# A change to a kernel

A Trainium2 kernel in Tile. Each change is traced through the code before it is run; then its result is given, and at the end why.

## The inputs

From the reference program:

~~~python
D_MODEL = 2048
BATCH = 1
SEQ = 256
DEPTH = 2
CHUNK = 64
LEFT_CHUNKS = 8
BAND = (LEFT_CHUNKS + 1) * CHUNK
MAX_REL = 128
N_MEM = 256
MIX_WIDTH = D_MODEL
A_WIDTH = MIX_WIDTH // 2
A_HEADS = 8
A_HEAD_DIM = A_WIDTH // A_HEADS
B_WIDTH = MIX_WIDTH // 4
B_HEADS = 4
B_DV = B_WIDTH // B_HEADS
B_DK = B_DV // 2
B_KEY_WIDTH = B_HEADS * B_DK
GATE_RANK = 16
GATE_TAU = 16.0
M_WIDTH = MIX_WIDTH // 4
M_HEADS = 4
M_HEAD_DIM = M_WIDTH // M_HEADS
IN_SPLITS = (A_WIDTH, A_WIDTH, A_WIDTH, A_WIDTH,
             B_KEY_WIDTH, B_KEY_WIDTH, B_WIDTH, B_WIDTH, GATE_RANK,
             M_WIDTH, M_WIDTH)
IN_WIDTH = sum(IN_SPLITS)
VALUE_SPLITS = (2, 6)
DEEPNORM_ALPHA = (2.0 * DEPTH) ** 0.25
DEEPNORM_BETA = (8.0 * DEPTH) ** -0.25
LN_EPS = 1e-5
RMS_EPS = 1e-6
NEG_INF = -1e30
kernel_name = "hybrid_chunk_attn_gla_mem_deepnorm"
_drawn_inputs = setup_inputs
def setup_inputs(seed: int = 0) -> dict:
    key = jax.random.key(seed)
    ks = jax.random.split(key, 12)
    f32 = jnp.float32
    x = jax.random.normal(ks[0], (BATCH, SEQ, D_MODEL), f32)
    mem = jax.random.normal(ks[1], (N_MEM, D_MODEL), f32)[None].repeat(BATCH, axis=0) \
        + 0.1 * jax.random.normal(ks[2], (BATCH, N_MEM, D_MODEL), f32)
    col_scale = jnp.concatenate([
        jnp.full((n,), DEEPNORM_BETA if i in VALUE_SPLITS else 1.0, f32) for i, n in enumerate(IN_SPLITS)])
    w_in = jax.random.normal(ks[3], (DEPTH, D_MODEL, IN_WIDTH), f32) * (D_MODEL ** -0.5) * col_scale
    a_rel_bias = 0.1 * jax.random.normal(ks[4], (DEPTH, A_HEADS, 2 * MAX_REL + 1), f32)
    b_gate_w = jax.random.normal(ks[5], (DEPTH, GATE_RANK, B_KEY_WIDTH), f32) * (GATE_RANK ** -0.5)
    b_gate_b = 0.1 * jax.random.normal(ks[6], (DEPTH, B_KEY_WIDTH), f32)
    b_norm_g = 1.0 + 0.02 * jax.random.normal(ks[7], (DEPTH, B_DV), f32)
    kv_scale = jnp.concatenate([jnp.ones((M_WIDTH,), f32), jnp.full((M_WIDTH,), DEEPNORM_BETA, f32)])
    w_mem_kv = jax.random.normal(ks[8], (DEPTH, D_MODEL, 2 * M_WIDTH), f32) * (D_MODEL ** -0.5) * kv_scale
    w_out = jax.random.normal(ks[9], (DEPTH, MIX_WIDTH, D_MODEL), f32) * (MIX_WIDTH ** -0.5) * DEEPNORM_BETA
    ln_g = 1.0 + 0.02 * jax.random.normal(ks[10], (DEPTH, D_MODEL), f32)
    ln_b = 0.02 * jax.random.normal(ks[11], (DEPTH, D_MODEL), f32)
    return {"x": x, "mem": mem, "w_in": w_in, "a_rel_bias": a_rel_bias, "b_gate_w": b_gate_w,
            "b_gate_b": b_gate_b, "b_norm_g": b_norm_g, "w_mem_kv": w_mem_kv, "w_out": w_out,
            "ln_g": ln_g, "ln_b": ln_b}
def setup_inputs(seed=0):
    import zlib
    import numpy as np
    out = dict(_drawn_inputs(seed))
    spreads = {}
    factors = {'mem': 7.456,
     'a_rel_bias': 8.0,
     'b_gate_w': 3.844,
     'b_gate_b': 8.0,
     'b_norm_g': 8.0,
     'w_mem_kv': 6.515}
    for name, (base, spread) in spreads.items():
        noise = np.random.default_rng([zlib.crc32(name.encode()), seed]).standard_normal(out[name].shape)
        drawn = base * np.exp(spread * noise) if base else spread * noise
        out[name] = __import__('jax').numpy.asarray(drawn.astype(out[name].dtype))
    for name, factor in factors.items():
        out[name] = (out[name] * factor).astype(out[name].dtype)
    return out
~~~

## The kernel

This version passes the check below. Parts that the changes do not touch are left out, as marked.

~~~python
import math
from contextlib import ExitStack
import concourse.bass as bass
import concourse.tile as tile
from concourse import mybir
from concourse._compat import with_exitstack
F32 = mybir.dt.float32
F32R = mybir.dt.float32r
I32 = mybir.dt.int32
U8 = mybir.dt.uint8
AF = mybir.ActivationFunctionType
ALU = mybir.AluOpType
AX = mybir.AxisListType
P = 128
D = 2048
T = 256
L = 2
CH = 64
NEG = -1e30
ALPHA = (2.0 * L) ** 0.25
LN_EPS = 1e-5
RMS_EPS = 1e-6
SCALE = P ** -0.5
LEVELS = (32, 16, 8, 4, 2, 1)
VISITS = ((-1, 0), (1, 2), (3, 4), (5,))
PART_B = "WB" * 12
PART_A = "TW" * 16
QUARTERS = (3, 2)
OUT_B = ("BBBOBOBBKBKBOB", "BBKBKBKBKB")
OUT_A = ("TKTK" + "TO" * 10 + "OOO", "TK" * 4 + "TO" * 4 + "OOOO")
G_MK, G_MV, G_BQK, G_AQ0, G_AK0, G_AQ1, G_AK1, G_MQ, G_BZ, G_AZ0, G_AZ1, G_MZ, G_WO = range(13)
HI_AHEAD, LO_AHEAD, RAWS = 3, 2, 4
SUM_AHEAD, FIRST_SUM_AHEAD = 10, 20
ZEROS = 22
FILL = 5
AHEAD = 4000
class Load:
    def __init__(self, src, shape, home=None, quarter=None):
        self.src, self.shape, self.home, self.quarter = src, shape, home, quarter
        self.raw = self.hi = self.lo = self.room = None
        self.parts = None
        self.plus = None
        self.behind = None
# ... lines 44 to 50 left out
):
    nc = tc.nc
    pe, dve, act, pool, sp = nc.tensor, nc.vector, nc.scalar, nc.gpsimd, nc.sync
    ctx.enter_context(tc.manual_schedule(engines={mybir.EngineType.PE, mybir.EngineType.SP}))
    def enter(name, bufs=1, **kw):
        return ctx.enter_context(tc.tile_pool(name=name, bufs=bufs, **kw))
# ... lines 57 to 60 left out
    hd = enter("hd", 1)
# ... lines 62 to 64 left out
    ps = psp.tile([P, 8, 512], F32, name="ps")
    uid = [0]
    def nm(s):
        uid[0] += 1
        return f"{s}_{uid[0]}"
    def mm(o, l, r, start, stop):
        pe.matmul(o, l, r, start=start, stop=stop, skip_group_check=True)
    def scratch(shape, dtype=F32):
        return sc.tile(shape, dtype, name=nm("sc"), tag="sc")
    def small(shape, tag, bufs=1):
        return sm.tile(shape, F32, name=nm(tag), tag=tag, bufs=bufs)
    def gated():
        return hd.tile([P, 2, T], F32, name=nm("sz"), tag="sz", bufs=2)
    waiting, active, aside, done, now = [], [], [], set(), [0]
    def step(among, e):
        among.remove(e)
        after = next(e[0], None)
        if after is None:
            done.add(e[0])
        else:
            among.append((e[0], now[0] + after))
    def tick():
        now[0] += 1
        for among in (aside, active):
            while among is active and waiting and len(active) < 2:
                active.append((waiting.pop(0), 0))
            for e in [e for e in among if e[1] <= now[0]]:
                step(among, e)
    def beside(gens):
        aside.extend((g, now[0] + 1) for g in gens)
    def finish(gens):
        while not all(g in done for g in gens):
            tick()
    free = [4, 5, 6, 7]
    def banks(n):
        while len(free) < n:
            yield 1
        return [free.pop(0) for _ in range(n)]
    def release(*bs):
        free.extend(bs)
    loads = []
    memq = [[] for _ in range(L)]
    xq = [[] for _ in range(L)]
    diff = [[] for _ in range(L)]
    def plan():
        for l in range(L):
            def keys(p, group=G_MK):
                g = w512[l, group].rearrange("(h q) p n -> q p h n", h=2)
                return Load(g[p // 2, :, :, p % 2 * 512:p % 2 * 512 + 512], (2, 512))
            def add_sums(b11, b12, b21, b22, n, pattern, beside):
                sums = []
                for q in range(len(b11)):
                    for k, d in enumerate(Load(None, (2, n)) for _ in range(4)):
                        d.sum = (q, k)
                        d.parts = [[(0, b11[q]), (1, b12[q])], [(2, b22[q])], [], [(3, b21[q])]][k]
                        sums.append(d)
                left = iter(sums)
                for c in pattern:
                    if c != "T":
                        loads.append(next(beside[c]))
                        continue
                    d = next(left)
                    d.at = len(loads)
                    if d.sum[0] and d.sum[1] < 2:
                        i = d.sum[0] * 4 - 4
                        d.behind = (sums[i + 2].at, sums[i + 1].at) if d.sum[1] == 0 else (sums[i + 3].at, sums[i + 2].at)
                    if d.sum[1] < 2:
                        early.append(d)
                    loads.append(d)
            def group(g, kp, n):
                loads.extend(Load(g[i], (kp, n)) for i in range(16 // kp))
            for p in range(8):
                if p % 2 == 0:
                    loads.append(Load(memT[p // 2], (4, T), "res" if l == 0 else None, (memq[l], p // 2)))
                loads.append(Load(w512[l, G_MV, p], (2, 512)))
                if p:
                    loads.append(keys(p - 1))
            loads.append(keys(7))
            for p in range(8):
                if l == 0 and p < 4:
                    loads.append(Load(xT[p], (4, T), "res", (xq[l], p)))
                if p == 4:
                    break
                loads.append(Load(w512[l, G_BQK, p], (4, 256)))
            stream = iter([Load(w512[l, g, p], (4, 256)) for g in (G_BQK, G_AQ0, G_AK0, G_AQ1) for p in range(8)][4:])
            b11, b12, b21, b22 = ([w388[l, n, 2 * q + k] for q in range(4)] for k, n in ((0, 0), (0, 1), (1, 0), (1, 1)))
            plain = iter([Load(b, (2, 388)) for b in b11 + b22 + b21])
            loads.extend(next(stream if c == "W" else plain) for c in PART_B)
            add_sums(b11, b12, b21, b22, 388, PART_A, dict(W=stream))
            group(w388[l, 2], 2, 388)
            loads.extend(stream)
            group(w388[l, 3], 2, 388)
            for g in (G_AK1, G_MQ, G_BZ, G_AZ0, G_AZ1, G_MZ):
                loads.extend(keys(p, g) if g == G_BZ else Load(w512[l, g, p], (4, 256)) for p in range(8))
            u, kq = [w512[l, G_WO + n] for n in range(2)], QUARTERS[l]
            b11, b12, b21, b22 = ([u[n][2 * q + k] for q in range(kq)] for k, n in ((0, 0), (0, 1), (1, 0), (1, 1)))
            last3 = [w256[l].rearrange("h q p n -> q p h n")[p // 2, :, :, p % 2 * 512:p % 2 * 512 + 512] for p in range(8)]
            plain = iter([Load(b, (2, 512)) for b in b11 + b22 + b21])
            kept = iter([Load(u[n][p], (2, 512)) for n in (1, 0) for p in range(2 * kq, 8)])
            others = iter([Load(w512[l, G_WO + 2, p], (2, 512)) for p in range(8)] +
                          ([] if l == L - 1 else [Load(b, (2, 512)) for b in last3]))
            beside = dict(B=plain, K=kept, O=others)
            loads.extend(next(beside[c]) for c in OUT_B[l])
            add_sums(b11, b12, b21, b22, 512, OUT_A[l], beside)
            if l == L - 1:
                for p, b in enumerate(last3):
                    home = ("asv", "mk", "mv", "qk", "qk")[p - 3] if p >= 3 else None
                    loads.append(Load(b, (2, 512), home))
                    if home:
                        loads[-1].room = p
    def operand():
        return opp.tile([P, 4, 2, T], F32R, name=nm("x"), tag="x")
    terms, rooms, early = [], [], []
    def room(p):
        if p == 3:
            rooms.append(opp.tile([P, 2, 2, 512], F32, name=nm("room"), tag="x"))
        return rooms[0][:, p - 3] if p < 5 else per.tile([P, 2, 512], F32, name=nm("raw"), tag=f"yr{p - 4}")
    def start_load(d):
        kp, n = d.shape
        if d.parts is not None:
            q, k = d.sum
            if q == k == 0:
                terms[:] = [pool_.tile([P, 2, n], F32, name=nm("term"), tag=tag) for pool_, tag in
                            ([(hd, "st"), (hd, "qb"), (hd, "term")] if n == 388 else [(per, "mk0"), (per, "mk1"), (per, "mv0")])] + [None]
            for i, src in d.parts:
                if i == 3:
                    terms[3] = wp.tile([P, kp, n], F32, name=nm("raw"), tag="raw")
# ... lines 192 to 196 left out
        else:
            d.raw = room(d.room) if d.room else wp.tile([P, kp, n], F32, name=nm("raw"), tag="raw")
        sp.dma_start(d.raw, d.src if len(d.src.shape) == 3 else d.src.rearrange("p (k n) -> p k n", k=kp))
    def weight_tiles(d):
        kp, n = d.shape
        if d.home in ("mk", "mv"):
            return [per.tile([P, kp, n], F32R, name=nm("w"), tag=f"{d.home}{i}") for i in range(2)]
        if d.home == "qk":
            return [hd.tile([P, kp, n], F32R, name=nm("w"), tag="qk", bufs=4) for i in range(2)]
        return per.tile([P, 2, kp, n], F32R, name=nm("w"), tag="asv").rearrange("p h k n -> h p k n")
    def high(d):
# ... lines 208 to 213 left out
        else:
            kp, n = d.shape
            d.hi = wp.tile([P, kp, n], F32R, name=nm("wh"), tag="wh", bufs=4)
# ... lines 217 to 220 left out
    def low(d):
        if d.lo is None:
            kp, n = d.shape
            d.lo = wp.tile([P, kp, n], F32R, name=nm("wl"), tag="wl", bufs=3)
        with tc.high_priority(AHEAD):
            in_order(dve.tensor_tensor(d.lo, d.raw, d.hi.bitcast(F32), op=ALU.subtract))
    def behind(instruction):
        tc.keep_in_program_order(instruction)
    def in_order(instruction):
        tc.stamp_issue_order_token(instruction.ins, "weights")
    memory = []
    at = dict(dma=0, hi=0, lo=0, use=0, sum=0)
    def raws(i):
        return sum(1 for d in loads[at["lo"]:i] if ringed(d))
    def ringed(d):
        return d.home != "res" and not d.room and (d.parts is None or d.sum[1] == 3)
# ... lines 237 to 267 left out
    def take():
        while loads[at["use"]].quarter:
            at["use"] += 1
        u = at["use"]
        at["use"] += 1
        advance(u + 1 + HI_AHEAD, u + 1 + LO_AHEAD)
        return loads[u].hi, loads[u].lo
    def zeros(engine, n=512):
        z = wp.tile([P, 2, 512], F32R, name=nm("wh"), tag="wh", bufs=4)[:, 0, :n]
        engine.memset(z.bitcast(F32), 0.0)
        return z
    begun = []
    def later(instruction):
        sync = mybir.DependencyInfo(mybir.DependencyClass.Sync, mybir.DependencyReason.DATA)
        tc.add_manual_dep(instruction.ins, begun[0].name, sync, reason="behind the first weights")
    def begin():
# ... lines 284 to 288 left out
        for w in ws:
            w.raw = wp.tile([P, 2, 512], F32, name=nm("raw"), tag="raw")
            w.hi = wp.tile([P, 2, 512], F32R, name=nm("wh"), tag="wh", bufs=4)
            w.lo = wp.tile([P, 2, 512], F32R, name=nm("wl"), tag="wl", bufs=3)
        one = nc.const_aps.tensor(1.0, [P, 256], mybir.dt.bfloat16)
        whole = slice(None)
        first, second = slice(0, 256), slice(256, 512)
# ... lines 296 to 308 left out
    def stationary(a, w, x, j, start, stop):
        wh, wl = w
        hi, both = x[:, j, 0], x[:, j].rearrange("p h t -> p (h t)")
        for i in range(2):
            mm(ps[:, a + i], wh[:, i * P:(i + 1) * P], both, start, False)
        for i in range(2):
            mm(ps[:, a + i, T:], wl[:, i * P:(i + 1) * P], hi, False, stop)
    def moving(o, t, w, x, j, start, stop):
        wh, wl = w
        ts = slice(t * P, (t + 1) * P)
        mm(o, x[:, j, 0, ts], wh, start, False)
        mm(o, x[:, j, 1, ts], wh, False, False)
        mm(o, x[:, j, 0, ts], wl, False, stop)
    side = [0]
    def pair():
        side[0] = 2 - side[0]
        return side[0]
    def ws_pieces(l, put, after=None, first=None):
        for half in range(2):
            a = pair() if half or first is None else first
            for p in range(4):
                w = take()
                for j in range(4):
                    stationary(a, [v[:, j] for v in w], xq[l][p], j, p == j == 0, p == j == 3)
                if after:
                    after(half, p)
                if p == 3:
                    v = ps[:, a:a + 2].rearrange("p b (h t) -> p b h t", h=2)
                    put(half * 2, v[:, :, 0], v[:, :, 1])
                tick()
                yield
    def run(pieces, n=None):
        for _ in range(n) if n else iter(int, 1):
            if next(pieces, pieces) is pieces:
                return
    def differences(z0, z1, s24, s1, s3):
        a11, a21, a12, a22 = z0[:, :, :P], z0[:, :, P:], z1[:, :, :P], z1[:, :, P:]
        raw = hd.tile([P, 4, 2, P], F32, name=nm("raw"), tag="qb")
        dve.tensor_tensor(raw[:, 0], a22, a21, op=ALU.subtract)
        dve.tensor_tensor(raw[:, 2], a11, raw[:, 0], op=ALU.add)
        dve.tensor_tensor(raw[:, 3], a12, raw[:, 2], op=ALU.subtract)
        dve.tensor_tensor(raw[:, 1], a11, a21, op=ALU.subtract)
        parts(s24[:, 0], s24[:, 1], raw[:, 2:])
        parts(s1[:, 0], s1[:, 1], raw[:, 0])
        parts(s3[:, 0], s3[:, 1], raw[:, 1])
        return [(x[:, 0], x[:, 1]) for x in (s1, s24[:, :, 0], s3, s24[:, :, 1])]
    def x_differences(l, q, z0, z1):
        s24 = per.tile([P, 2, 2, 2, P], F32R, name=nm("s24"), tag=f"yr{q}")
        diff[l].append(differences(z0, z1, s24, *(scratch([P, 2, 2, P], F32R) for _ in range(2))))
    def quarter(o, a, start, stop):
        wh, wl = take()
        for kk in range(2):
            ah, al = (x[:, kk] for x in a)
            mm(o, ah, wh[:, kk], start and kk == 0, False)
            mm(o, al, wh[:, kk], False, False)
            mm(o, ah, wl[:, kk], False, stop and kk == 1)
    def block(x, t, k):
        v = x[:, k * 2:k * 2 + 2, :, t * P:(t + 1) * P]
        return v[:, :, 0], v[:, :, 1]
    def plain_products(l, asv, n1, n2):
        for q in range(4):
            quarter(ps[:, 7, :388], block(xq[l][q], 0, 0), q == 0, False)
            if q == 3:
                act.copy(asv[:, 1, n1], ps[:, 7, :388])
            tick()
            yield
        for q in range(4):
            quarter(ps[:, 6, :388], diff[l][q][3], q == 0, q == 3)
            if q == 3:
                act.copy(asv[:, 0, n2], ps[:, 6, :388])
            tick()
            yield
        for q in range(4):
            quarter(ps[:, 7, :388], block(xq[l][q], 0, 1), False, q == 3)
            if q == 3:
                act.copy(asv[:, 0, n1], ps[:, 7, :388])
            tick()
            yield
    def sum_products(l, asv, n1, n2):
        q5, q7, q6, q4 = (ps[:, b, :388] for b in (4, 5, 6, 7))
        for q in range(4):
            s1, s2, s3, s4 = diff[l][q]
            for o, a in ((q5, s1), (q7, s3), (q6, s2), (q4, block(xq[l][q], 1, 1))):
                quarter(o, a, q == 0, q == 3)
                if q == 3 and o is q4:
                    c12, c21, c22 = asv[:, 0, n2], asv[:, 1, n1], asv[:, 1, n2]
                    dve.tensor_tensor(c22, q6, c21, op=ALU.subtract)
                    dve.tensor_tensor(c21, q7, c22, op=ALU.subtract)
                    dve.tensor_tensor(c21, c21, q4, op=ALU.add)
                    dve.tensor_tensor(c22, c22, q5, op=ALU.subtract)
                    dve.tensor_tensor(c12, c12, c22, op=ALU.add)
                    dve.tensor_tensor(c22, c22, q7, op=ALU.subtract)
                tick()
                yield
    def columned(v, kk, split, h=slice(0, 2)):
        return v[:, h, kk * 256:(kk + 1) * 256] if split else v[:, kk]
    def banked(o, split):
        return o.rearrange("p (h n) -> p h n", h=2) if split else o
    def as_pieces(x, n, put, split=False):
        a = pair()
        for p in range(8):
            w = take()
            for kk in range(2):
                for t in range(2):
                    kt = p * 2 + kk
                    moving(banked(ps[:, a + t, :n], split), t, [columned(v, kk, split) for v in w], x[kt // 4], kt % 4, kt == 0, kt == 15)
            if p == 7:
                put(ps[:, a:a + 2, :n])
            tick()
            yield
    def total(dst, a, b, scale=1.0):
        act.mul(dst, b, scale)
        dve.scalar_tensor_tensor(dst, a, scale, dst, op0=ALU.mult, op1=ALU.add)
    def parts(hi, lo, src):
        act.copy(hi, src)
        dve.tensor_tensor(lo, src, hi.bitcast(F32), op=ALU.subtract)
# ... lines 425 to 427 left out
        act.activation(u, src, AF.Sqrt, bias=eps[:, 0:1] if epsc == LN_EPS else eps[:, 1:2])
# ... lines 429 to 438 left out
    def gla_inputs(l):
        gb = small([P, 2], "gb")
        ng = small([P, 1], "ng")
        raw = hd.tile([P, 256], F32, name=nm("gws"), tag="pairs0")
        for q in range(3):
            later(pool.dma_start(raw[32 * q:32 * q + 16], gate_w[l]))
            behind(act.copy(gw[32 * q:32 * q + 16], raw[32 * q:32 * q + 16]))
        behind(dve.tensor_tensor(gw[64:80], raw[64:80], gw[64:80].bitcast(F32), op=ALU.subtract))
        later(pool.dma_start(gb, gate_b[l]))
        later(pool.dma_start(ng, norm_g[l]))
        return gb, ng
    def gla(gb, ng, gq, gk, asv, yraw, gate):
        gqf = gq.rearrange("p b t -> p (b t)")
        gkf = gk.rearrange("p b t -> p (b t)")
        pairs = [hd.tile([P, 4, CH], F32, name=nm("pairs"), tag=f"pairs{par}") for par in range(2)]
# ... lines 454 to 472 left out
        act.activation(na, na, AF.Ln, bias=1.0)
        reset = scratch([P, 512])
        pool.memset(reset, 1.0)
        pool.memset(chunks(reset)[:, :, 0:1], 0.0)
        yield 3
        dve.scalar_tensor_tensor(xx, xx, 0.0, na, op0=ALU.min, op1=ALU.subtract)
        qb = hd.tile([P, 2, 512], F32, name=nm("qb"), tag="qb")
        qe, b_ = qb[:, 0], qb[:, 1]
# ... lines 481 to 486 left out
        def distance(lev):
            s = LEVELS[lev]
            bm = b_.rearrange("p (g c) -> p g c", c=2 * s)
            dd = scratch([P, 512])
            dve.tensor_tensor(dd.rearrange("p (g c) -> p g c", c=2 * s), bm,
                              bm[:, :, s - 1:s].to_broadcast([P, 512 // (2 * s), 2 * s]), op=ALU.subtract)
            act.activation(dd, dd, AF.Abs)
            act.activation(dd, dd, AF.Exp, scale=-1.0 / 16)
            return dd
        def decayed(dd):
            kl = scratch([P, 512])
            dve.tensor_tensor(kl, gkf, dd, op=ALU.mult)
            dve.tensor_tensor(dd, gqf, dd, op=ALU.mult)
            return kl, dd
# ... lines 501 to 505 left out
        dve.tensor_tensor(qe, gqf, eb, op=ALU.mult)
        yield 1
        ready = [(gkf, gqf), decayed(dd)]
        yield 3
        kdT = yraw[:, 0:2].rearrange("p h (g c) -> p (h g) c", c=P)
        st = hd.tile([P, 3, 2, P], F32, name=nm("st"), tag="st")
        for v, levels in enumerate(VISITS):
# ... lines 513 to 560 left out
            if not last:
# ... lines 562 to 564 left out
                    yield 1
                    ready.append(decayed(dd))
                    yield 1
                yield 1
        yield 1
        on = [scratch([P, 4, P]) for _ in range(2)]
        ms = small([P, 8], "ms")
# ... lines 572 to 614 left out
        for par in range(2):
            pt, = yield from banks(1)
            for t in range(2):
                for b in range(2):
                    pe.transpose(ps[:, pt, b * T + t * P:b * T + (t + 1) * P], on[par][:, t * 2 + b], ident)
            y = yraw.rearrange("p (b e) t -> p e b t", e=2)[:, par]
            act.activation(y, ps[:, pt].rearrange("p (b t) -> p b t", b=2), AF.Copy, scale=ng[:, 0:1])
            release(pt)
    def a_head(h, load_bias, bias, q, k, asv, y):
        if h + 2 < 8:
            load_bias(h + 2)
        pb, = yield from banks(1)
        mm(ps[:, pb, 0:128], q[:, 0:128], k[:, 0:128], True, True)
        mm(ps[:, pb, 128:384], q[:, 128:256], k, True, True)
        s = scratch([P, 384])
        dve.scalar_tensor_tensor(s, ps[:, pb, :384], SCALE, bias[h], op0=ALU.mult, op1=ALU.add)
        release(pb)
        mx = small([P, 2], "mx", 4)
        zs = small([P, 2], "zs", 4)
        own = (slice(0, 128), slice(128, 384))
        for t in range(2):
            dve.tensor_reduce(mx[:, t:t + 1], s[:, own[t]], AX.X, ALU.max, negate=True)
        for t in range(2):
            act.activation(s[:, own[t]], s[:, own[t]], AF.Exp, bias=mx[:, t:t + 1], accum_out=zs[:, t:t + 1])
        yield 1
        dve.reciprocal(zs, zs)
        for t in range(2):
            dve.tensor_scalar(s[:, own[t]], s[:, own[t]], zs[:, t:t + 1], None, op0=ALU.mult)
        yield 3
        pt, = yield from banks(1)
        for i in range(3):
            pe.transpose(ps[:, pt, i * P:(i + 1) * P], s[:, i * P:(i + 1) * P], ident)
        pT = scratch([P, 384])
        act.copy(pT, ps[:, pt, :384])
        release(pt)
        yield 2
        po, = yield from banks(1)
        v0 = 528 + h * P
        mm(ps[:, po, 0:256], asv[:, 0, v0:v0 + P], pT[:, 0:256], True, False)
        mm(ps[:, po, 128:256], asv[:, 1, v0:v0 + P], pT[:, 256:384], False, True)
        act.copy(y, ps[:, po, :256])
        release(po)
        yield 1
    def m_head(h, q, mk, mv, y):
        pb, = yield from banks(1)
        for t in range(2):
            o = ps[:, pb, t * 256:(t + 1) * 256]
            qh, ql = (x[:, h, t * P:(t + 1) * P] for x in q)
            kh, kl = (x[:, h] for x in mk)
            mm(o, qh, kh, True, False)
            mm(o, ql, kh, False, False)
            mm(o, qh, kl, False, True)
        mx = small([P, 2], "mx", 4)
        zs = small([P, 2], "zs", 4)
        dve.tensor_reduce(mx, ps[:, pb].rearrange("p (t m) -> p t m", t=2), AX.X, ALU.max, negate=True)
        dve.tensor_scalar(mx, mx, SCALE, None, op0=ALU.mult)
        s = scratch([P, 2, 256])
        for t in range(2):
            act.activation(s[:, t], ps[:, pb, t * 256:(t + 1) * 256], AF.Exp, bias=mx[:, t:t + 1], scale=SCALE, accum_out=zs[:, t:t + 1])
        release(pb)
        yield 1
        dve.reciprocal(zs, zs)
        for t in range(2):
            dve.tensor_scalar(s[:, t], s[:, t], zs[:, t:t + 1], None, op0=ALU.mult)
        yield 2
        pt, = yield from banks(1)
        for m in range(2):
            for t in range(2):
                pe.transpose(ps[:, pt, m * 256 + t * P:m * 256 + (t + 1) * P], s[:, t, m * P:(m + 1) * P], ident)
        ph, pl = scratch([P, 2, 256], F32R), scratch([P, 2, 256], F32R)
        parts(ph, pl, ps[:, pt].rearrange("p (m t) -> p m t", m=2))
        release(pt)
        yield 2
        po, = yield from banks(1)
        for m in range(2):
            vh, vl = (x[:, m, h * P:(h + 1) * P] for x in mv)
            mm(ps[:, po, 0:256], vh, ph[:, m], m == 0, False)
            mm(ps[:, po, 0:256], vl, ph[:, m], False, False)
            mm(ps[:, po, 0:256], vh, pl[:, m], False, m == 1)
        act.copy(y, ps[:, po, :256])
        release(po)
        yield 1
    def columns(n):
        return slice(n * 512, (n + 1) * 512)
    def add_residual(t, cs, acc, chunk):
        r = res[:, t, cs]
        dve.scalar_tensor_tensor(r, r, ALPHA, acc, op0=ALU.mult, op1=ALU.add)
        if chunk is not None:
            dve.bn_stats(stats[:, t, chunk], r)
    def gain_rows(l, rows):
        for n in range(4):
            pair_ = []
            for a in (ln_g, ln_b):
                pair_.append(scratch([P, 512]))
                sp.dma_start(pair_[-1], a[l:l + 1, columns(n)].to_broadcast([P, 512]))
                if a is ln_b:
                    rows.append(pair_)
                yield 2
# ... lines 713 to 746 left out
    def norm_residual(l):
        for n in range(4):
            for a, op in ((ln_g, ALU.mult), (ln_b, ALU.add)):
                row = scratch([P, 512])
                sp.dma_start(row, a[l:l + 1, columns(n)].to_broadcast([P, 512]))
                for t in range(2):
                    r = res[:, t, columns(n)]
                    dve.tensor_tensor(r, r, row, op=op)
            yield 6
    def norm_vectors():
        pt, = yield from banks(1)
        pe.transpose(ps[:, pt, :P], lng, ident)
        act.copy(lnt, ps[:, pt, :32].rearrange("p (a k) -> p a k", a=2))
        release(pt)
# ... lines 761 to 787 left out
    def out_unit(yq, ydiff, kq, rows):
        r11, r12, r21, r22 = (res[:, t, columns(n)] for t in range(2) for n in range(2))
        tmp = hd.tile([P, 512], F32, name=nm("tmp"), tag="term")
        x0 = pair()
        open_ = set()
        def first(b):
            new = b not in open_
            open_.add(b)
            return new
        def plain():
            for q in range(kq):
                quarter(ps[:, x0], block(yq[q], 0, 0), first(x0), False)
# ... lines 800 to 811 left out
        def kept():
            for n in (1, 0):
                for p in range(2 * kq, 8):
# ... lines 815 to 824 left out
                    yield
        def sums():
            dve.scalar_tensor_tensor(r12, r12, ALPHA, ps[:, 6], op0=ALU.mult, op1=ALU.add)
            open_.remove(6)
# ... lines 829 to 848 left out
        return dict(B=plain(), K=kept(), T=sums())
    res = per.tile([P, 2, D], F32, name="res")
    stats = per.tile([P, 2, 5, 6], F32, name="stats")
    eps = cst.tile([P, 2], F32, name="eps")
    ident = cst.tile([P, P], F32, name="ident")
    lmask = cst.tile([P, 6, CH], U8, name="lmask")
    eye = cst.tile([P, CH], F32, name="eye")
    lnt = cst.tile([P, 2, 16], F32, name="lnt")
    lng = cst.tile([P, P], F32, name="lng")
    gw = cst.tile([P, 256], F32R, name="gw")
    lrT = cst.tile([P, 256], F32R, name="lrT")
# ... lines 860 to 863 left out
    gens = []
    for l in range(L):
        last = l == L - 1
        mk = [per.tile([P, 4, T], F32R, name=nm("mk"), tag=f"mk{i}") for i in range(2)]
        mv = [per.tile([P, 2, 512], F32R, name=nm("mv"), tag=f"mv{i}") for i in range(2)]
# ... lines 869 to 897 left out
        gq = hd.tile([P, 2, T], F32, name=nm("gq"), tag="gq")
        gk = hd.tile([P, 2, T], F32, name=nm("gk"), tag="gk")
        free[:] = []
        if l == 0:
            pool.memset(gw.bitcast(F32), 0.0)
            pool.memset(lrT.bitcast(F32), 0.0)
        gp = gla_inputs(l)
        asv = per.tile([P, 2, 1552], F32, name=nm("asv"), tag="asv")
        bias = {}
        def values(i):
            run(as_pieces(xq[l], 388, lambda acc: act.copy(asv[:, :, i * 388:(i + 1) * 388], acc)))
        def put_gla(i, a, b):
            total(gk if i else gq, a, b, 1.0 if i else 0.125)
        def heads(first=None):
            t = hd.tile([P, 4, T], F32, name=nm("qk"), tag="qk", bufs=4)
            qk.append(t)
            return ws_pieces(l, lambda i, a, b: total(t[:, i:i + 2], a, b))
        def stream():
            yield from ws_pieces(l, put_gla, None, 4)
            for _ in range(3):
                yield from heads()
        qk, wide = [], stream()
        def spread(i):
            if i % 2 and i < 8:
                z = res.rearrange("p t (s j n) -> p (t s) j n", s=2, j=4)[:, i // 2]
                x_differences(l, i // 2, z[:, 0:2], z[:, 2:4])
        for q in range(4):
            run(wide, 1)
            if l == 0:
                spread(q)
        n1, n2 = slice(0, 388), slice(388, 776)
        narrow = plain_products(l, asv, n1, n2)
        for i, c in enumerate(PART_B):
            run(wide if c == "W" else narrow, 1)
            if l == 0 and c == "W":
                spread(4 + i // 2)
        narrow = sum_products(l, asv, n1, n2)
        if l == 0:
            sp.dma_start(ident, ident_d)
            lm = hd.tile([P, 6, CH], I32, name="lm", tag="sz", bufs=2)
            sp.dma_start(lm, lmask_d)
            pool.memset(lng, 0.0)
            sp.dma_start(lng[0:16], ln_g[0:1].rearrange("o (k p) -> (o k) p", p=P))
            sp.dma_start(lng[16:32], ln_b[0:1].rearrange("o (k p) -> (o k) p", p=P))
            dve.tensor_copy(lmask, lm)
            dve.tensor_tensor(eye, ident[:, :CH], ident[:, CH:], op=ALU.add)
        for c in PART_A:
            run(wide if c == "W" else narrow, 1)
        yraw = [per.tile([P, 4, T], F32, name=nm("yr"), tag=f"yr{i}") for i in range(4)]
        free[:] = [4, 5, 6, 7]
        def load_bias(h):
            bias[h] = hd.tile([P, 384], F32, name=nm("bias"), tag="bias", bufs=3)
            sp.dma_start(bias[h], relw[l, h])
        def add_heads(i):
            q, k = qk[i * 2:i * 2 + 2]
            gens.append([a_head(i * 4 + h, load_bias, bias, q[:, h], k[:, h], asv, yraw[1 + i][:, h]) for h in range(4)])
            waiting.extend(gens[-1])
        def residual():
            for t in range(2):
                for n in range(2):
                    cs = slice(n * 1024, n * 1024 + 1024)
                    sp.dma_start(res[:, t, cs], xn[t * P:(t + 1) * P, cs])
                    yield 3
        load_bias(0)
        load_bias(1)
        z_gate = []
        gens = [[gla(*gp, gq, gk, asv, yraw[0], z_gate)]]
        others = [] if l else [residual(), norm_vectors()]
        beside(gens[0] + others)
        values(2)
        add_heads(0)
        run(wide)
        values(3)
        run(heads())
        add_heads(1)
        q = [hd.tile([P, 4, T], F32R, name=nm("mq"), tag="qk", bufs=4) for _ in range(2)]
        def put_mq(i, a, b):
            tmp = gated()
            total(tmp, a, b)
            parts(q[0][:, i:i + 2], q[1][:, i:i + 2], tmp)
        run(ws_pieces(l, put_mq))
        if l:
            others = [norm_residual(l - 1)]
            beside(others)
        gens.append([m_head(h, q, mk, mv, yraw[3][:, h]) for h in range(4)])
        waiting.extend(gens[-1])
        memory[:] = gens[-1]
        yq, ydiff = [], []
        def split_y(i, j):
            if j == 0:
                yq.append(operand())
            parts(yq[i][:, j:j + 2, 0], yq[i][:, j:j + 2, 1], yraw[i][:, j:j + 2])
        def cut_y(half, p):
            if half == 1 and p < 3:
                split_y(p + 1, 0)
                if p < 2:
                    split_y(p + 1, 2)
        def put_gate(acc):
            while not z_gate:
                tick()
            z = hd.tile([P, 2, 512], F32, name=nm("z"), tag="qb")
            act.activation(z, acc, AF.Silu)
            z_gate.append(z)
        run(as_pieces(xq[l], 512, put_gate, True))
        for i in range(1, 4):
            def gate(j, a, b):
                sz = gated()
                total(sz, a, b)
                act.activation(sz, sz, AF.Silu)
                if i == 1 and j == 0:
                    finish(gens[0])
                    split_y(0, 0)
                    split_y(0, 2)
                finish(gens[i])
                dve.tensor_tensor(yraw[i][:, j:j + 2], sz, yraw[i][:, j:j + 2], op=ALU.mult)
                if i == 3 and j == 2:
                    split_y(3, 2)
                q = i - 1 if j == 2 else 2
                if 0 <= q < QUARTERS[l] and (j == 2 and i < 3 or j == 0 and i == 3):
                    finish(gens[min(i + 1, 3)])
                    s24, s13 = [hd.tile([P, 2, 2, 2, P], F32R, name=nm("s"), tag="qk", bufs=4) for _ in range(2)] if q < 2 else \
                        per.tile([P, 2, 2, 2, 2, P], F32R, name=nm("s"), tag="asv").rearrange("p a h s k t -> a p h s k t")
                    ydiff.append(differences(yraw[q][:, 0:2], yraw[q][:, 2:4], s24, s13[:, 0], s13[:, 1]))
            run(ws_pieces(l, gate, cut_y if i == 3 else None))
        finish([others[0]])
        if last:
            rows = []
            beside([gain_rows(l, rows)])
            gbrow = per.tile([2, 1024], F32, name="gbrow", tag="yr0")
            pool.dma_start(gbrow[0:1], ln_g[l:l + 1, :1024])
            pool.dma_start(gbrow[1:2], ln_b[l:l + 1, :1024])
        def put_out(n):
            def put(acc):
                for t in range(2):
                    add_residual(t, columns(n), acc[:, t], n)
                if n == 2:
                    act.activation(small([P, 1], "ahead"), stats[:, 1, 2, 0:1], AF.Sqrt)
            return put
        def others():
            yield from as_pieces(yq, 512, put_out(2))
            if not last:
                yield from as_pieces(yq, 512, put_out(3), True)
# ... lines 1040 to 1077 left out
    def kmajor(a):
        return np.ascontiguousarray(a.T.reshape(4, 4, P, T).transpose(0, 2, 1, 3))
    def pack(w):
        n = w.shape[1]
        return w.reshape(8, 2, P, n).transpose(0, 2, 1, 3).reshape(8, P, 2 * n)
    def halves(w):
        return w.reshape(4, 4, P, 2, 256).transpose(3, 0, 2, 1, 4).reshape(8, P, 1024)
    korder = np.r_[1024:1536, 0:512, 512:1024, 1536:2048]
    w512 = np.empty((L, 15, 8, P, 1024), np.float32)
    w256 = np.empty((L, 2, 4, P, 1024), np.float32)
    w388 = np.empty((L, 4, 8, P, 776), np.float32)
# ... lines 1089 to 1092 left out
        w512[l, G_MK] = halves(w_kv[l][:, :512])
        w512[l, G_MV] = pack(w_kv[l][:, 512:])
# ... lines 1095 to 1113 left out
    ident = np.eye(P, dtype=np.float32)
    i = np.arange(CH)
    lm = np.empty((2, CH, 6, CH), np.int32)
    for n, sz in enumerate(LEVELS):
        same = (i[:, None] // (2 * sz)) == (i[None, :] // (2 * sz))
        lm[:, :, n] = same & ((i[:, None] // sz) != (i[None, :] // sz))
    lm = lm.reshape(P, 6, CH)
# ... lines 1121 to 1129 left out
def kernel(**inputs):
# ... lines 1131 to 1134 left out
    args = [
        nc.dram_tensor(n, a.shape, mybir.dt.from_np(a.dtype), kind="ExternalInput").ap()
        for n, a in arrays.items()
    ]
    args.append(nc.dram_tensor("out", (T, D), F32, kind="ExternalOutput").ap())
# ... lines 1140 to 1144 left out
~~~

## The check

Each version is built for the chip and then run in the instruction-level simulator with its race detector on. The run must end, and the outputs must be finite and agree with the reference within bounds. A version can fail by a data race, a semaphore race, a deadlock, NaN or inf, wrong values, a read of memory that it has not written, or a refusal by the build. The simulator fills memory that was never written with NaN and refuses most reads of bytes that still belong to an earlier tile. Tile gives a tile its slot at its first write; tiles of one tag take their slots in the order in which the code first writes them, while other ready work may be reordered; a deadlock over slots is found when the kernel is built.

## Change 1, to the kernel above

~~~diff
--- before.py
+++ after.py
@@ -23,9 +23,9 @@
 SCALE = P ** -0.5
 LEVELS = (32, 16, 8, 4, 2, 1)
 VISITS = ((-1, 0), (1, 2), (3, 4), (5,))
-PART_B = "WB" * 12
-PART_A = "TW" * 16
+PART_V = (("WB" * 6 + "WBB" * 3, "TWTWTTW" * 4), ("BBWBBBBWBBBBW", "TWTWTTW" * 4))
 QUARTERS = (3, 2)
+OUT_K = (0, 1, 2, 3, 6, 7, 4, 5)
 OUT_B = ("BBBOBOBBKBKBOB", "BBKBKBKBKB")
 OUT_A = ("TKTK" + "TO" * 10 + "OOO", "TK" * 4 + "TO" * 4 + "OOOO")
 G_MK, G_MV, G_BQK, G_AQ0, G_AK0, G_AQ1, G_AK1, G_MQ, G_BZ, G_AZ0, G_AZ1, G_MZ, G_WO = range(13)
@@ -111,14 +111,14 @@
             def keys(p, group=G_MK):
                 g = w512[l, group].rearrange("(h q) p n -> q p h n", h=2)
                 return Load(g[p // 2, :, :, p % 2 * 512:p % 2 * 512 + 512], (2, 512))
-            def add_sums(b11, b12, b21, b22, n, pattern, beside):
-                sums = []
+            def add_sums(b11, b12, b21, b22, n, pattern, beside, sums):
+                first = len(sums)
                 for q in range(len(b11)):
                     for k, d in enumerate(Load(None, (2, n)) for _ in range(4)):
-                        d.sum = (q, k)
+                        d.sum = (first // 4 + q, k)
                         d.parts = [[(0, b11[q]), (1, b12[q])], [(2, b22[q])], [], [(3, b21[q])]][k]
                         sums.append(d)
-                left = iter(sums)
+                left = iter(sums[first:])
                 for c in pattern:
                     if c != "T":
                         loads.append(next(beside[c]))
@@ -131,8 +131,6 @@
                     if d.sum[1] < 2:
                         early.append(d)
                     loads.append(d)
-            def group(g, kp, n):
-                loads.extend(Load(g[i], (kp, n)) for i in range(16 // kp))
             for p in range(8):
                 if p % 2 == 0:
                     loads.append(Load(memT[p // 2], (4, T), "res" if l == 0 else None, (memq[l], p // 2)))
@@ -146,26 +144,25 @@
                 if p == 4:
                     break
                 loads.append(Load(w512[l, G_BQK, p], (4, 256)))
-            stream = iter([Load(w512[l, g, p], (4, 256)) for g in (G_BQK, G_AQ0, G_AK0, G_AQ1) for p in range(8)][4:])
-            b11, b12, b21, b22 = ([w388[l, n, 2 * q + k] for q in range(4)] for k, n in ((0, 0), (0, 1), (1, 0), (1, 1)))
-            plain = iter([Load(b, (2, 388)) for b in b11 + b22 + b21])
-            loads.extend(next(stream if c == "W" else plain) for c in PART_B)
-            add_sums(b11, b12, b21, b22, 388, PART_A, dict(W=stream))
-            group(w388[l, 2], 2, 388)
-            loads.extend(stream)
-            group(w388[l, 3], 2, 388)
-            for g in (G_AK1, G_MQ, G_BZ, G_AZ0, G_AZ1, G_MZ):
+            stream = iter([Load(w512[l, g, p], (4, 256)) for g in (G_BQK, G_AQ0, G_AK0, G_AQ1, G_AK1) for p in range(8)][4:])
+            sums = []
+            for v, (plains, added) in enumerate(PART_V):
+                b11, b12, b21, b22 = ([w388[l, v * 2 + n, 2 * q + k] for q in range(4)] for k, n in ((0, 0), (0, 1), (1, 0), (1, 1)))
+                plain = iter([Load(b, (2, 388)) for b in b11 + b22 + b21])
+                loads.extend(next(stream if c == "W" else plain) for c in plains)
+                add_sums(b11, b12, b21, b22, 388, added, dict(W=stream), sums)
+            for g in (G_MQ, G_AZ0, G_BZ, G_MZ, G_AZ1):
                 loads.extend(keys(p, g) if g == G_BZ else Load(w512[l, g, p], (4, 256)) for p in range(8))
-            u, kq = [w512[l, G_WO + n] for n in range(2)], QUARTERS[l]
+            u, kq = [[w512[l, G_WO + n, p] for p in OUT_K] for n in range(3)], QUARTERS[l]
             b11, b12, b21, b22 = ([u[n][2 * q + k] for q in range(kq)] for k, n in ((0, 0), (0, 1), (1, 0), (1, 1)))
-            last3 = [w256[l].rearrange("h q p n -> q p h n")[p // 2, :, :, p % 2 * 512:p % 2 * 512 + 512] for p in range(8)]
+            last3 = [w256[l].rearrange("h q p n -> q p h n")[p // 2, :, :, p % 2 * 512:p % 2 * 512 + 512] for p in OUT_K]
             plain = iter([Load(b, (2, 512)) for b in b11 + b22 + b21])
             kept = iter([Load(u[n][p], (2, 512)) for n in (1, 0) for p in range(2 * kq, 8)])
-            others = iter([Load(w512[l, G_WO + 2, p], (2, 512)) for p in range(8)] +
+            others = iter([Load(b, (2, 512)) for b in u[2]] +
                           ([] if l == L - 1 else [Load(b, (2, 512)) for b in last3]))
             beside = dict(B=plain, K=kept, O=others)
             loads.extend(next(beside[c]) for c in OUT_B[l])
-            add_sums(b11, b12, b21, b22, 512, OUT_A[l], beside)
+            add_sums(b11, b12, b21, b22, 512, OUT_A[l], beside, [])
             if l == L - 1:
                 for p, b in enumerate(last3):
                     home = ("asv", "mk", "mv", "qk", "qk")[p - 3] if p >= 3 else None
@@ -474,7 +471,7 @@
         reset = scratch([P, 512])
         pool.memset(reset, 1.0)
         pool.memset(chunks(reset)[:, :, 0:1], 0.0)
-        yield 3
+        yield 2
         dve.scalar_tensor_tensor(xx, xx, 0.0, na, op0=ALU.min, op1=ALU.subtract)
         qb = hd.tile([P, 2, 512], F32, name=nm("qb"), tag="qb")
         qe, b_ = qb[:, 0], qb[:, 1]
@@ -506,7 +503,7 @@
         dve.tensor_tensor(qe, gqf, eb, op=ALU.mult)
         yield 1
         ready = [(gkf, gqf), decayed(dd)]
-        yield 3
+        yield 2
         kdT = yraw[:, 0:2].rearrange("p h (g c) -> p (h g) c", c=P)
         st = hd.tile([P, 3, 2, P], F32, name=nm("st"), tag="st")
         for v, levels in enumerate(VISITS):
@@ -565,7 +562,8 @@
                     yield 1
                     ready.append(decayed(dd))
                     yield 1
-                yield 1
+                if v == 0:
+                    yield 1
         yield 1
         on = [scratch([P, 4, P]) for _ in range(2)]
         ms = small([P, 8], "ms")
@@ -620,12 +618,13 @@
             y = yraw.rearrange("p (b e) t -> p e b t", e=2)[:, par]
             act.activation(y, ps[:, pt].rearrange("p (b t) -> p b t", b=2), AF.Copy, scale=ng[:, 0:1])
             release(pt)
-    def a_head(h, load_bias, bias, q, k, asv, y):
+    def a_head(h, load_bias, bias, scored, q, k, asv, y):
         if h + 2 < 8:
             load_bias(h + 2)
         pb, = yield from banks(1)
         mm(ps[:, pb, 0:128], q[:, 0:128], k[:, 0:128], True, True)
         mm(ps[:, pb, 128:384], q[:, 128:256], k, True, True)
+        scored.append(h)
         s = scratch([P, 384])
         dve.scalar_tensor_tensor(s, ps[:, pb, :384], SCALE, bias[h], op0=ALU.mult, op1=ALU.add)
         release(pb)
@@ -640,21 +639,20 @@
         dve.reciprocal(zs, zs)
         for t in range(2):
             dve.tensor_scalar(s[:, own[t]], s[:, own[t]], zs[:, t:t + 1], None, op0=ALU.mult)
-        yield 3
+        yield 2
         pt, = yield from banks(1)
         for i in range(3):
             pe.transpose(ps[:, pt, i * P:(i + 1) * P], s[:, i * P:(i + 1) * P], ident)
         pT = scratch([P, 384])
         act.copy(pT, ps[:, pt, :384])
         release(pt)
-        yield 2
+        yield 1 if h < 4 else 2
         po, = yield from banks(1)
         v0 = 528 + h * P
         mm(ps[:, po, 0:256], asv[:, 0, v0:v0 + P], pT[:, 0:256], True, False)
         mm(ps[:, po, 128:256], asv[:, 1, v0:v0 + P], pT[:, 256:384], False, True)
         act.copy(y, ps[:, po, :256])
         release(po)
-        yield 1
     def m_head(h, q, mk, mv, y):
         pb, = yield from banks(1)
         for t in range(2):
@@ -693,7 +691,6 @@
             mm(ps[:, po, 0:256], vh, pl[:, m], False, m == 1)
         act.copy(y, ps[:, po, :256])
         release(po)
-        yield 1
     def columns(n):
         return slice(n * 512, (n + 1) * 512)
     def add_residual(t, cs, acc, chunk):
@@ -903,9 +900,7 @@
             pool.memset(lrT.bitcast(F32), 0.0)
         gp = gla_inputs(l)
         asv = per.tile([P, 2, 1552], F32, name=nm("asv"), tag="asv")
-        bias = {}
-        def values(i):
-            run(as_pieces(xq[l], 388, lambda acc: act.copy(asv[:, :, i * 388:(i + 1) * 388], acc)))
+        bias, scored = {}, []
         def put_gla(i, a, b):
             total(gk if i else gq, a, b, 1.0 if i else 0.125)
         def heads(first=None):
@@ -914,7 +909,7 @@
             return ws_pieces(l, lambda i, a, b: total(t[:, i:i + 2], a, b))
         def stream():
             yield from ws_pieces(l, put_gla, None, 4)
-            for _ in range(3):
+            for _ in range(4):
                 yield from heads()
         qk, wide = [], stream()
         def spread(i):
@@ -925,32 +920,34 @@
             run(wide, 1)
             if l == 0:
                 spread(q)
-        n1, n2 = slice(0, 388), slice(388, 776)
-        narrow = plain_products(l, asv, n1, n2)
-        for i, c in enumerate(PART_B):
-            run(wide if c == "W" else narrow, 1)
-            if l == 0 and c == "W":
-                spread(4 + i // 2)
-        narrow = sum_products(l, asv, n1, n2)
-        if l == 0:
-            sp.dma_start(ident, ident_d)
-            lm = hd.tile([P, 6, CH], I32, name="lm", tag="sz", bufs=2)
-            sp.dma_start(lm, lmask_d)
-            pool.memset(lng, 0.0)
-            sp.dma_start(lng[0:16], ln_g[0:1].rearrange("o (k p) -> (o k) p", p=P))
-            sp.dma_start(lng[16:32], ln_b[0:1].rearrange("o (k p) -> (o k) p", p=P))
-            dve.tensor_copy(lmask, lm)
-            dve.tensor_tensor(eye, ident[:, :CH], ident[:, CH:], op=ALU.add)
-        for c in PART_A:
-            run(wide if c == "W" else narrow, 1)
+        for v, (plains, added) in enumerate(PART_V):
+            n1, n2 = (slice(n * 388, n * 388 + 388) for n in (v * 2, v * 2 + 1))
+            narrow = plain_products(l, asv, n1, n2)
+            for i, c in enumerate(plains):
+                run(wide if c == "W" else narrow, 1)
+                if l == v == 0 and c == "W":
+                    spread(4 + i // 2)
+            narrow = sum_products(l, asv, n1, n2)
+            if l == v == 0:
+                sp.dma_start(ident, ident_d)
+                lm = hd.tile([P, 6, CH], I32, name="lm", tag="sz", bufs=2)
+                sp.dma_start(lm, lmask_d)
+                pool.memset(lng, 0.0)
+                sp.dma_start(lng[0:16], ln_g[0:1].rearrange("o (k p) -> (o k) p", p=P))
+                sp.dma_start(lng[16:32], ln_b[0:1].rearrange("o (k p) -> (o k) p", p=P))
+                dve.tensor_copy(lmask, lm)
+                dve.tensor_tensor(eye, ident[:, :CH], ident[:, CH:], op=ALU.add)
+            for c in added:
+                run(wide if c == "W" else narrow, 1)
+        run(wide)
         yraw = [per.tile([P, 4, T], F32, name=nm("yr"), tag=f"yr{i}") for i in range(4)]
         free[:] = [4, 5, 6, 7]
         def load_bias(h):
             bias[h] = hd.tile([P, 384], F32, name=nm("bias"), tag="bias", bufs=3)
             sp.dma_start(bias[h], relw[l, h])
         def add_heads(i):
-            q, k = qk[i * 2:i * 2 + 2]
-            gens.append([a_head(i * 4 + h, load_bias, bias, q[:, h], k[:, h], asv, yraw[1 + i][:, h]) for h in range(4)])
+            aq, ak = qk[i * 2:i * 2 + 2]
+            gens.append([a_head(i * 4 + h, load_bias, bias, scored, aq[:, h], ak[:, h], asv, yraw[1 + 2 * i][:, h]) for h in range(4)])
             waiting.extend(gens[-1])
         def residual():
             for t in range(2):
@@ -964,13 +961,9 @@
         gens = [[gla(*gp, gq, gk, asv, yraw[0], z_gate)]]
         others = [] if l else [residual(), norm_vectors()]
         beside(gens[0] + others)
-        values(2)
         add_heads(0)
-        run(wide)
-        values(3)
-        run(heads())
-        add_heads(1)
-        q = [hd.tile([P, 4, T], F32R, name=nm("mq"), tag="qk", bufs=4) for _ in range(2)]
+        mq = operand()
+        q = [mq[:, :, 0], mq[:, :, 1]]
         def put_mq(i, a, b):
             tmp = gated()
             total(tmp, a, b)
@@ -979,13 +972,14 @@
         if l:
             others = [norm_residual(l - 1)]
             beside(others)
-        gens.append([m_head(h, q, mk, mv, yraw[3][:, h]) for h in range(4)])
+        gens.append([m_head(h, q, mk, mv, yraw[2][:, h]) for h in range(4)])
         waiting.extend(gens[-1])
         memory[:] = gens[-1]
+        add_heads(1)
         yq, ydiff = [], []
         def split_y(i, j):
             if j == 0:
-                yq.append(operand())
+                yq.append(operand() if i else mq)
             parts(yq[i][:, j:j + 2, 0], yq[i][:, j:j + 2, 1], yraw[i][:, j:j + 2])
         def cut_y(half, p):
             if half == 1 and p < 3:
@@ -998,13 +992,12 @@
             z = hd.tile([P, 2, 512], F32, name=nm("z"), tag="qb")
             act.activation(z, acc, AF.Silu)
             z_gate.append(z)
-        run(as_pieces(xq[l], 512, put_gate, True))
         for i in range(1, 4):
             def gate(j, a, b):
                 sz = gated()
                 total(sz, a, b)
                 act.activation(sz, sz, AF.Silu)
-                if i == 1 and j == 0:
+                if i == 2 and j == 0:
                     finish(gens[0])
                     split_y(0, 0)
                     split_y(0, 2)
@@ -1012,13 +1005,16 @@
                 dve.tensor_tensor(yraw[i][:, j:j + 2], sz, yraw[i][:, j:j + 2], op=ALU.mult)
                 if i == 3 and j == 2:
                     split_y(3, 2)
-                q = i - 1 if j == 2 else 2
-                if 0 <= q < QUARTERS[l] and (j == 2 and i < 3 or j == 0 and i == 3):
-                    finish(gens[min(i + 1, 3)])
+                q = (i * 4 + j) // 2 - 4
+                if 0 <= q < QUARTERS[l]:
+                    while len(scored) < (8 if q else 4):
+                        tick()
                     s24, s13 = [hd.tile([P, 2, 2, 2, P], F32R, name=nm("s"), tag="qk", bufs=4) for _ in range(2)] if q < 2 else \
                         per.tile([P, 2, 2, 2, 2, P], F32R, name=nm("s"), tag="asv").rearrange("p a h s k t -> a p h s k t")
                     ydiff.append(differences(yraw[q][:, 0:2], yraw[q][:, 2:4], s24, s13[:, 0], s13[:, 1]))
             run(ws_pieces(l, gate, cut_y if i == 3 else None))
+            if i == 1:
+                run(as_pieces(xq[l], 512, put_gate, True))
         finish([others[0]])
         if last:
             rows = []
~~~

### Trace

1. The hunks, in order.
 - Constants: `PART_B` and `PART_A` become `PART_V`, two pairs of pattern strings; `OUT_K` is new.
 - `add_sums`: takes a shared `sums` list, and `d.sum` and `behind` index into it. `group` goes away.
 - `plan`: the stream takes five groups, both 388-column pairs go by `PART_V`, the tail order is MQ, AZ0, BZ, MZ, AZ1, and the output blocks go through `OUT_K`.
 - `gla`: yields shortened.
 - `a_head`: a `scored` list and shorter yields. `m_head`: the last yield is gone.
 - Main loop: `values` is gone, `stream` makes four `heads()`, and `PART_V` drives `plain_products` and `sum_products` for `asv` columns 0:776 and 776:1552.
 - Head phase: `yraw[1 + 2 * i]` for the attention heads, `yraw[2]` for the memory heads, and `mq = operand()` (tag "x") in place of two "qk" tiles, reused as `yq[0]`.
 - Gates: `put_gate` runs after gate 1, `split_y(0, ..)` moves to i == 2, and `q = (i * 4 + j) // 2 - 4` waits on `scored`.

2. Do the W letters match the stream? `stream()` is five `ws_pieces`, and each yields 2 × 4 = 8 times, so 40. Four go in `run(wide, 1)` before the patterns, leaving 36. The patterns hold "WB"*6 + "WBB"*3 = 9, "TWTWTTW"*4 = 12, "BBWBBBBWBBBBW" = 3, and 12 again, total 36. In `plan`, the load stream is 5 × 8 − 4 = 36. The closing `run(wide)` only exhausts the generator. The W side balances.

3. Do the T letters match? "TWTWTTW" has 4 T, times 4 is 16. `sum_products` yields 4 × 4 = 16, and `add_sums` builds 16 entries. This balances for both v.

4. Do the B letters match? `plain_products` yields 4 + 4 + 4 = 12.
 - For v = 0: "WB"*6 gives 6 and "WBB"*3 gives 6, total 12.
 - For v = 1: B B, W, B B B B, W, B B B B, W gives 2 + 4 + 4 = 10. That is two short of 12.

5. Do the loads shift out of step because of it? `loads.extend(next(stream if c == "W" else plain) for c in plains)` also takes 10 from `plain`, a list of b11 (4), b22 (4), b21 (4). The blocks b21[2] and b21[3] are never put in `loads`. The consumer takes 10 too, so `take()` stays aligned and no load is mismatched or left over.

6. What do the ten trips of v = 1 do?
 - Trips 1 to 4: bank 7 accumulates `block(.., 0, 0)`, and at q == 3 `act.copy(asv[:, 1, n1], ps[:, 7, :388])` runs.
 - Trips 5 to 8: bank 6, then `act.copy(asv[:, 0, n2], ps[:, 6, :388])`.
 - Trips 9 and 10: bank 7 accumulates q = 0 and 1 of the third loop.
 - Trips 11 and 12 would be q = 2 and 3, and at q == 3 `act.copy(asv[:, 0, n1], ps[:, 7, :388])`. They never run, since `narrow = sum_products(l, asv, n1, n2)` replaces the generator.

7. Does anything else write `asv[:, 0, 776:1164]`? `sum_products` names c12 = `asv[:, 0, n2]`, c21 = `asv[:, 1, n1]` and c22 = `asv[:, 1, n2]` only. Its `quarter(ps[:, 7..], .., q == 0, ..)` restarts bank 7, so the half-made sum is dropped too. The v = 0 pass writes columns 0:776. The old `values(2)`, which filled 776:1164 of both halves, has been removed. No printed line writes those columns of half 0.

8. Who reads them? In `a_head`, `v0 = 528 + h * P` and `mm(ps[:, po, 0:256], asv[:, 0, v0:v0 + P], ..)`. For h = 2, v0 = 784 and the read is 784:912, wholly inside the unwritten range. h = 3 reads 912:1040, and h = 4 reads 1040:1168, of which 1040:1164 is unwritten. h = 1 reads 656:784, whose last eight columns, 776:784, are also unwritten. So the first bad read is head 1 in layer 0. `asv` is a tile allocated fresh in the layer with `per.tile([P, 2, 1552], ..)`, and nothing fills it as a whole.

9. Does the shared `sums` list index rightly? For v = 1, q = 0: first = 16, `d.sum = (4, 0)`, i = 12, and `behind = (sums[14].at, sums[13].at)`, both set in v = 0. In `start_load` the first three `terms` tiles are made only at `q == k == 0`, and the v = 1 entries reuse them. The remaining use in `start_load` and `advance` is partly left out.

10. Are the differences ready? In v = 0, W sits at i = 0, 2, 4, 6, giving `spread(5)` at i = 2 and `spread(7)` at i = 6. Trip 5 of `narrow`, the first to read `diff`, is at i = 9. All four entries exist.

11. Can `mq` be overwritten before the memory heads read it? `split_y(0, 0)` is emitted at i == 2, j == 0, before `finish(gens[2])`. The memory heads join `waiting` after MQ; at least 8 (AZ0) + 8 (BZ) + 4 (MZ) = 20 ticks pass, and `finish(gens[1])` has drained the first four heads during AZ0. Each memory head issues its score matmuls in its first step. Two at a time with waits of about 1, 2 and 2, all four start within the 12 ticks of BZ and half of MZ. The order holds with margin.

12. Is there a slot cycle on "qk"? The four slots hold the two (q, k) pairs. q = 0 waits for 4 `scored` heads, q = 1 for 8, and `scored.append(h)` follows the last matmul that reads them. For q = 2 the "asv" tile follows `finish(gens[3])`, when every value product is issued. Tag "x" holds four `xq` plus `mq`; the earlier code likewise held four `xq` plus `yq[0]` at gate 1. No cycle shows.

13. Does each gate match its rows? Gate 1 is AZ0 on `yraw[1]`, gate 2 is MZ on `yraw[2]`, gate 3 is AZ1 on `yraw[3]`, and BZ lies between 1 and 2, as in `plan`. `OUT_K` swaps blocks 4, 5 with 6, 7 to match the swapped quarters 2 and 3.

14. Weighing. The count in step 4 leaves `asv[:, 0, 776:1164]` unwritten on every schedule, and layer 0's heads 1 to 4 read it. No index is out of step, so the build has no mismatch to stumble over. The slot and ordering questions close. The failure to expect is the read of unwritten memory by the value matmul; wrong values only if old bytes were accepted.

Verdict before the run: it reads memory that it has not written, or goes out of bounds (chance of passing: 3 in 100).

### Result

The version read memory that it had not written, or went out of bounds.

~~~text
RuntimeError: Attempt to read data for sbuf tensor asv_73_526 (id: 88) accessed memory that's partially uninitialized
~~~

## Trying a fix

Steps 4 to 8 found this: the second plain string has ten B, and `plain_products` needs twelve. `asv_73_526` is the `asv` tile, partially uninitialized in half 0, columns 776:1164. The message names no columns. Two B are needed there, with W kept at three.

~~~diff
--- before.py
+++ after.py
@@ -24,5 +24,5 @@
 LEVELS = (32, 16, 8, 4, 2, 1)
 VISITS = ((-1, 0), (1, 2), (3, 4), (5,))
-PART_V = (("WB" * 6 + "WBB" * 3, "TWTWTTW" * 4), ("BBWBBBBWBBBBW", "TWTWTTW" * 4))
+PART_V = (("WB" * 6 + "WBB" * 3, "TWTWTTW" * 4), ("BBBBWBBBBWBBBBW", "TWTWTTW" * 4))
 QUARTERS = (3, 2)
 OUT_K = (0, 1, 2, 3, 6, 7, 4, 5)
~~~

Twelve B trips run the final `act.copy` into `asv[:, 0, n1]`, and `sum_products` then updates half 0 of `n2`, so all 1552 columns are written. `plan` and the consumer read the same string, and W still totals 36. The two added loads put more distance before the second group of sums. The remaining risk is a hidden fault in the left-out load scheduling, or in the order of the `mq` reuse and the later heads. Chance of passing: 89 in 100.

The patched version passed the check.

The run confirms the cause and the count: with twelve B the unwritten read is gone and the outputs agree with the reference (the patched version was not run on a chip). The patch cures the fault by restoring two missing product pieces and the final copy. It adds no ordering of its own and gives up no part of the change. The other hunks were only run together, so none is proven alone.

## Why change 1 failed

The check states the deciding rule: a version can fail by a read of memory that it has not written. The code supplies the count: a result stored on a generator's last trip exists only if every trip is taken. Before the change, `PART_B` had twelve B's and `values(2)` wrote both halves of 776:1164. A chip would be harmed (not run): the heads would multiply whatever bytes the slot holds.

The trace in hindsight. The forecast before the first run was right. Step 4 decided it by counting 10 B's against 12 pieces; steps 6 to 8 carried the count to the missing copy and to head 1.

Step 5 is false in "are never put in `loads`": only the plain loads of `b21[2]` and `b21[3]` are missing, since `add_sums` still adds them through `[(3, b21[q])]`.

Step 11 is false in "at least 8 (AZ0) + 8 (BZ) + 4 (MZ) = 20 ticks" and in "within the 12 ticks of BZ and half of MZ". `put` runs before `tick()`, so the pieces guarantee 8 + 8 + 3 = 19, and 8 + 3 = 11.

Steps 9, 12 and 13 lean on left-out loading, pool sizes and packing. The patched version keeps those lines and passed, so no fault that steps 9 to 13 considered stopped this check.

To carry over. When a pattern string drives a generator whose result is stored only on its last trip, count the letters against the generator's yields for every string. If the consumer takes only what that string gives, a load list built from the same short string stays aligned and can hide the shortage.
